# A change to a kernel

A Trainium2 kernel in raw Bass. Each change is traced through the code before it is run; then its result is given, and at the end why.

## The inputs

From the reference program:

~~~python
D_MODEL = 1024
BATCH = 1
SEQ = 256
DEPTH = 2
GRID_W = 64
CTX_LEN = 256
HEAD_DIM = 64
ATT_Q_HEADS = 8
ATT_KV_HEADS = 2
ATT_WINDOW = 128
ATT_BLOCK = 128
RET_HEADS = 4
RET_CHUNK = 128
RET_K_SCALE = HEAD_DIM ** -0.5
CONV_CH = 256
CONV_WIDTH = 31
ROPE_BASE = 10000.0
ROPE_FREQS = HEAD_DIM // 4
D_ATT = ATT_Q_HEADS * HEAD_DIM
D_RET = RET_HEADS * HEAD_DIM
D_MIX = D_ATT + D_RET + CONV_CH
ATT_KV_W = ATT_KV_HEADS * HEAD_DIM
C_ATT_K = 0
C_ATT_V = C_ATT_K + ATT_KV_W
C_RET_K = C_ATT_V + ATT_KV_W
C_RET_V = C_RET_K + D_RET
KV_COLS = C_RET_V + D_RET
C_ATT_Q = KV_COLS
C_RET_Q = C_ATT_Q + D_ATT
C_RET_G = C_RET_Q + D_RET
C_CONV = C_RET_G + D_RET
IN_COLS = C_CONV + 2 * CONV_CH
D_FF = 2816
N_EXPERTS = 8
TOP_K = 2
D_FF_EXPERT = 3584
N_DENSE = (DEPTH + 1) // 2
N_MOE = DEPTH // 2
EPS = 1e-6
NEG_INF = -1e30
kernel_name = 'hybrid_parallel_heads_dit_block'
~~~

The reference program's inputs, by name, type and shape:

~~~text
x: float32 [1, 256, 1024]
c: float32 [1, 1024]
ctx: float32 [1, 256, 1024]
c_ctx: float32 [1024]
ada_w: float32 [2, 1024, 6144]
ada_b: float32 [2, 6144]
norm1_w: float32 [2, 1024]
norm2_w: float32 [2, 1024]
w_in: float32 [2, 1024, 2304]
w_out: float32 [2, 1024, 1024]
q_norm_w: float32 [2, 64]
k_norm_w: float32 [2, 64]
attn_sink: float32 [2, 8]
ret_decay_f: float32 [2, 4]
ret_decay_b: float32 [2, 4]
ret_gn_w: float32 [2, 256]
conv_w: float32 [2, 31, 256]
conv_b: float32 [2, 256]
conv_ln_w: float32 [2, 256]
conv_ln_b: float32 [2, 256]
ffn_w_gate: float32 [1, 1024, 2816]
ffn_w_up: float32 [1, 1024, 2816]
ffn_w_down: float32 [1, 2816, 1024]
router_w: float32 [1, 1024, 8]
moe_w_gate: float32 [1, 8, 1024, 3584]
moe_w_up: float32 [1, 8, 1024, 3584]
moe_w_down: float32 [1, 8, 3584, 1024]
~~~

## The kernel

This version passes the check below. Parts that the changes do not touch are left out, as marked.

~~~python
from contextlib import ExitStack
import concourse.bass as bass
from concourse import mybir
ALU = mybir.AluOpType
ACT = mybir.ActivationFunctionType
AX = mybir.AxisListType
F32 = mybir.dt.float32
F32R = mybir.dt.float32r
I32 = mybir.dt.int32
P = 128
D_MODEL, SEQ, CTX_LEN, DEPTH = 1024, 256, 256, 2
HEAD_DIM, Q_HEADS, KV_HEADS, RET_HEADS = 64, 8, 2, 4
# ... lines 13 to 18 left out
NT = 2 * TT
C_K, C_V, C_RK, C_RV, C_Q, C_RQ, C_RG, C_CONV, IN_COLS = 0, 128, 256, 512, 768, 1280, 1536, 1792, 2304
# ... lines 21 to 53 left out
    part = np.arange(P)
# ... lines 55 to 97 left out
def build(nc, io, place):
    ctx = ExitStack()
    with ctx:
# ... lines 101 to 110 left out
        _, YS_t = phase(("gap_ys", TT * D_MODEL, F32), ("YS", 2 * D_MODEL, F32R))
# ... lines 112 to 156 left out
        bank = [ctx.enter_context(nc.psum_tensor(f"bank{i}", [P, 512], F32)) for i in range(8)]
        VB, AB, OB = bank[0:4], bank[4:7], bank[7]
        rows_bank = (OB, VB[3], VB[3])
# ... lines 160 to 162 left out
        ident = table("identity")
# ... lines 164 to 166 left out
        KB = 256
        raw_t, parts_t = phase(("raw", 32 * KB, F32), ("parts", 64 * KB, F32R))
        row_t = [None] * 3
        for group, row_kb in ((0, 92), (1, 27), (2, 27)):
            _, row_t[group] = phase((f"gap_row{group}", row_kb * KB, F32), (f"row{group}", SLICE, F32))
        _, RT_t = phase(("gap_RT", 76 * KB, F32), ("RT", 8 * KB, F32))
        _, more0_t, _, more1_t = phase(("gap_more0", 104 * KB, F32), ("more0", 8 * KB, F32), ("gap_more1", 8 * KB, F32), ("more1", 8 * KB, F32))
        _, PT_t = phase(("gap_PT", 64 * KB, F32), ("PT", 8 * KB, F32))
        _, CA0_t = phase(("gap_CA0", 92 * KB, F32), ("CA0", 2 * KB, F32))
        _, distance_t = phase(("gap_distance", 80 * KB, F32), ("distance", 4 * KB, F32))
        CBW = SEQ + CONV_WIDTH - 1
        (_, AD_t, CB_t, AKT, _, decay_t, SC_t, gb, _, VW_t, hTr_t, proj_t, QK_t, RO_t, ST_t, mask_t) = phase(
# ... lines 179 to 182 left out
        _, heads_t, _, hTf_t, _, xn_t = phase(
            ("gap_heads", 96 * KB, F32), ("heads", 8 * KB, F32), ("gap_hTf", 24 * KB, F32), ("hTf", 16 * KB, F32),
            ("gap_xn", 12 * KB, F32), ("xn", 16 * KB, F32))
        _, SG_t, YG_t, _, HFr_t, HF_t = phase(
            ("gap_sg", 88 * KB, F32), ("SG", 4 * KB, F32), ("YG", 4 * KB, F32), ("gap_hfr", 32 * KB, F32),
            ("HFr", 44 * KB, F32R), ("HF", 4 * KB, F32))
        _, XEr_t, HTr_t, SA_t, ACC_t, PA_t, XF_t, HE_t, SCAT_t, _, SGE_t, GBX = phase(
# ... lines 190 to 192 left out
        _, xnx_t = phase(("gap_xnx", 24 * KB, F32), ("xnx", 8 * KB, F32))
        _, hx0_t, _, hx1_t = phase(("gap_hx0", 88 * KB, F32), ("hx0", 4 * KB, F32), ("gap_hx1", 80 * KB, F32), ("hx1", 4 * KB, F32))
        _, hxc_t = phase(("gap_hxc", 72 * KB, F32), ("hxc", 8 * KB, F32))
# ... lines 196 to 209 left out
        PT = PT_t[:, :].rearrange("p (b k) -> p b k", b=4)
# ... lines 211 to 224 left out
        RT = RT_t[:, :].rearrange("p (b t n) -> p b t n", b=4, t=NT)
# ... lines 226 to 247 left out
        YS = YS_t[:, :].rearrange("p (two n) -> p two n", two=2)
# ... lines 249 to 255 left out
        rows_out, cols_full, vectors_full = sem("modulation_rows_ready"), sem("modulation_columns_full"), sem("vectors_full")
# ... lines 257 to 303 left out
        v_step, a_step, p_step = sem("vector_step"), sem("scalar_step"), sem("gpsimd_step")
# ... lines 305 to 331 left out
        def cols(w, a, b, k0=0, k1=KT):
            return w[k0 * P:k1 * P, a:b].rearrange("(k p) n -> p k n", p=P)
        IN_SLICES = [(C_Q, C_RQ), (0, 384), (384, 768), (C_RQ, C_CONV), (C_CONV, IN_COLS)]
        HALVES = ((0, KT // 2), (KT // 2, KT))
# ... lines 336 to 340 left out
        ADA_FIRST = [0, 2 * EARLY, 2 * EARLY + 2 * ADA_SLICES, 4 * ADA_SLICES]
# ... lines 342 to 344 left out
        def ada_item(layer, s, half, r):
            w = io["ada_w"][layer][:, s * SLICE:(s + 1) * SLICE].rearrange("(p k) n -> p k n", k=KT)
            k0, k1 = HALVES[half]
            order_in.append((True, len(adas)))
            adas.append((w[:, k0:k1, :], s, half, r))
# ... lines 350 to 358 left out
        for layer in range(DEPTH):
# ... lines 360 to 363 left out
            for a, b in IN_SLICES:
                for k0, k1 in HALVES:
                    split_item([cols(io["w_in"][layer], a, b, k0, k1)], k1 - k0, b - a, n % 2, (n + layer) % 2)
# ... lines 367 to 369 left out
            for h in range(2):
                for k0, k1 in HALVES:
                    split_item([cols(io["w_out"][layer], h * SLICE, (h + 1) * SLICE, k0, k1)],
                               k1 - k0, SLICE, n % 2, (n + layer) % 2)
# ... lines 374 to 413 left out
        def _(pe):
# ... lines 415 to 417 left out
            def open_v(name=None):
                n = n_v[0]
                n_v[0] += 1
                turn_v[0] = (turn_v[0] + 1) % ring_v[0]
                b = VB[turn_v[0]]
                if turn_v[0] in user_v:
                    pe.wait_ge(v_done, user_v[turn_v[0]] + 1)
                user_v[turn_v[0]] = n
                v_bank.append(b)
                if name:
                    job[name] = n
                return b
            def next_a(name, free, count):
                n = n_a[0]
                n_a[0] += 1
                i = n % len(AB)
                if i in user_a:
                    pe.wait_ge(*user_a[i])
                user_a[i] = (free, count)
                a_bank.append(AB[i])
                if name:
                    full[name] = n
                return AB[i]
            def open_a(name=None):
                d_a[0] += 1
                if name:
                    job[name] = d_a[0] - 1
                return next_a(name, a_done, d_a[0])
            def open_mix(layer, t, half):
                mixed[layer, t, half] = len(mixed) + 1
                return next_a(("mix", layer, t, half), mix_lo, len(mixed))
            def next_item():
                n = n_i[0]
                n_i[0] += 1
                _, k, width, _, s = items[n]
                pe.wait_ge(lo_ready, n + 1)
                hi, lo = (parts[:, s, i, 0:k * width].rearrange("p (k n) -> p k n", k=k) for i in range(2))
                return n, hi, lo
            def part_used(n, mm):
                n_u[0] += 1
                mm.then_inc(slot_used, 1)
                last_use[n] = (slot_used, n_u[0])
            def three(out, st, mv, start, stop):
# ... lines 461 to 466 stand in the diff
                n_h[0] += 1
                group = 0 if n < ADA_FIRST[1] else 1 if n < ADA_FIRST[2] else 2
                opening, closing = n == ADA_FIRST[group], n + 1 == ADA_FIRST[group + 1]
                _, s, half, r = adas[n]
                pe.wait_ge(raw_loaded[r], 16 * ada_loaded[n])
                w = ada_slot(r)
                b = rows_bank[group]
                c0 = COND_PAD - 2 * s
                for j in range(KT // 2):
                    mm = nc.tensor.matmul(b[32 * j:32 * j + 32, :], cond[:, half * KT // 2 + j, c0:c0 + 32], w[:, j, :],
                                          start=opening, stop=closing)
                mm.then_inc(ada_used, 1)
            def fold_rows(group):
                c0, c1 = ((0, 2 * EARLY), (0, ADA_COLS), (2 * EARLY, ADA_COLS))[group]
                fold = table("fold")[:, c0:c1]
                bias = table("bias_mixed" if group == 1 else "bias_same")[0:2 * ADA_SLICES, c0:c1]
                for j in range(SLICE // P):
                    out = OB[:, ADA_COLS * j + c0:ADA_COLS * j + c1]
                    nc.tensor.matmul(out, row[group][:, j * P:(j + 1) * P], fold, start=True, stop=False)
                    mm = nc.tensor.matmul(out, biasr[:, j * P:(j + 1) * P], bias, start=False, stop=True)
                mm.then_inc(cols_full, 1)
            def turn_vectors():
                after(small_in, 16 * N_COLUMNS)
                nc.tensor.transpose(OB[:, 96:96 + 2 * KT + 2], vrows[:, :], ident[0:2 * KT + 2, 0:2 * KT + 2])\
                    .then_inc(vectors_full, 1)
            def turn_normalized(streams, first_chunk=0, last_chunk=KT):
                if first_chunk == 0:
                    after(xn_ready, TT * len(streams))
                for kp, s in [(kp, s) for kp in range(KT // 2) for s in streams][first_chunk:last_chunk]:
                    b = open_v(("normalized", n_norm[0], kp, s)) if s == 0 else open_a(("normalized", n_norm[0], kp, s))
                    for kk in range(2):
                        for t in range(TT):
                            k = 2 * kp + kk
                            mm = nc.tensor.transpose(b[:, (kk * TT + t) * P:(kk * TT + t + 1) * P],
                                                     xn[:, s * TT + t, k * P:(k + 1) * P], ident)
                    mm.then_inc(v_full if s == 0 else a_full, 1)
                if last_chunk >= len(streams) * KT // 2:
                    n_norm[0] += 1
            def turn_stream(s):
                after(xn_ready, TT)
                for kp in range(KT // 2):
                    name = ("stream", s, kp)
                    b = open_v(name) if s else open_a(name)
                    for kk in range(2):
                        for t in range(TT):
                            k = 2 * kp + kk
                            src = xn[:, TT + t, k * P:(k + 1) * P] if s else xnx[:, t, k * P:(k + 1) * P]
                            mm = nc.tensor.transpose(b[:, (kk * TT + t) * P:(kk * TT + t + 1) * P], src, ident)
                    mm.then_inc(v_full if s else a_full, 1)
            def project_in(layer):
                for a, b_ in IN_SLICES[:-1]:
                    if a == C_RQ:
                        ring_v[0], turn_v[0] = 3, turn_v[0] % 3
                    tiles = range(NT) if layer == 0 or b_ <= C_Q else range(TT)
                    outs = [(open_v if t % 2 == 0 else open_a)(("in", layer, a, t)) for t in tiles]
                    for k0, k1 in HALVES:
                        n, hi, lo = next_item()
                        for t in tiles:
                            if a == C_Q and t % TT == 0:
                                after(h_lo, KT // 4)
                            if layer and t == TT and a == 0 and k0 == 0:
                                after(h_lo, KT // 2)
                            if layer and t == 1 and a == C_Q and k0:
                                turn_stream(1)
                            tok = slice(t * P, (t + 1) * P)
                            for k in range(k0, k1):
                                mm = three(outs[t][:, 0:b_ - a], (hTr[:, 0, k, tok], hTr[:, 1, k, tok]),
                                           (hi[:, k - k0, :], lo[:, k - k0, :]), k == 0, k == KT - 1)
                            if k1 == KT:
                                mm.then_inc(v_full if t % 2 == 0 else a_full, 1)
                        if k0 == 0:
                            part_used(n, mm)
                    last_use[n] = (a_full, n_a[0])
            def conv_slice(layer):
                cols_ = (SEQ + CTX_LEN) if layer == 0 else SEQ
                bank_ = VB[3]
                loaded, done = {}, 0
                for ct in range(2):
                    for half in (1, 0):
                        if done:
                            pe.wait_ge(conv_gone, CONV_OUTS * layer + done)
                        else:
                            pe.wait_ge(v_done, user_v[3] + 1)
                        done += 1
                        c0 = half * CONV_CH + ct * P
                        for k in range(KT):
                            if k // 4 not in loaded:
                                loaded[k // 4] = next_item()
                            n, hi, lo = loaded[k // 4]
                            mm = three(bank_[:, 0:cols_], (hi[:, k % 4, c0:c0 + P], lo[:, k % 4, c0:c0 + P]),
# ... lines 557 to 564 left out
            def turn_heads(layer):
                b = open_v(("taps", layer))
                for ct in range(2):
                    mm = nc.tensor.transpose(b[:, ct * 32:ct * 32 + CONV_WIDTH],
                                             convwr[:, ct * P:(ct + 1) * P], ident[0:CONV_WIDTH, 0:CONV_WIDTH])
# ... lines 570 to 572 left out
                for t in tiles_of(layer):
                    b = open_v()
                    for i, c in enumerate((C_RQ, C_RQ + P, C_RK, C_RK + P)):
                        mm = nc.tensor.transpose(b[:, i * P:(i + 1) * P], proj[:, t, c:c + P], ident)
                    mm.then_inc(v_full, 1)
            def turn_qk(layer):
                bk = OB
                for t in range(NT):
# ... lines 581 to 583 left out
                    if t in tiles_of(layer):
                        for r in range(4):
                            mm = nc.tensor.transpose(b[:, r * P:(r + 1) * P],
                                                     QK[:, t, 2 * r:2 * r + 2, :].rearrange("p h d -> p (h d)"), ident)
                        mm.then_inc(a_full, 1)
                    mm = nc.tensor.transpose(bk[:, t * P:(t + 1) * P],
                                             QK[:, t, 8:10, :].rearrange("p h d -> p (h d)"), ident)
                    mm.then_inc(att_done, 1)
            def states():
                b = open_v()
# ... lines 594 to 601 left out
            def retention(layer, conv):
                pieces = 1 if layer == 0 else 2
                def scores(s, h):
                    b = open_v(("decayed", layer, s, h))
# ... lines 606 to 612 left out
                def apply(s, h, outs):
                    pe.wait_ge(v_done, job[("decayed", layer, s, h)] + 1)
                    for it in range(TT):
                        for jt in range(TT):
                            mm = nc.tensor.matmul(outs[it][:, h * 64:(h + 1) * 64],
# ... lines 618 to 623 left out
                for s in ((0, 1) if layer == 0 else (0,)):
                    for _ in range(pieces):
# ... lines 626 to 628 left out
                    outs = [open_a(("inner", layer, s)), open_a()]
                    for h in range(RET_HEADS):
# ... lines 631 to 633 left out
                        for _ in range(pieces):
                            next(conv)
                        apply(s, h, outs)
                assert next(conv, None) is None
                turn_qk(layer)
                for t in range(TT):
                    b = open_v()
# ... lines 641 to 644 left out
            def turn_attended(layer, t):
                b = open_mix(layer, t, 0)
                for i in range(4):
                    c = C_Q + i * P
                    mm = nc.tensor.transpose(b[:, i * P:(i + 1) * P], proj[:, t, c:c + P], ident)
                mm.then_inc(a_full, 1)
            def attention(layer):
# ... lines 652 to 655 left out
                def scores(n):
                    t, r, g = its[n]
                    b = open_v()
                    k0 = 0 if t < TT else SEQ
                    nc.tensor.matmul(b[:, k0:2 * SEQ], AQT[64 * g:64 * g + 64, r, t, :], AKT[64 * g:64 * g + 64, k0:],
                                     start=True, stop=True).then_inc(v_full, 1)
                def turn(n):
# ... lines 663 to 665 left out
                    for kb in range(0 if t < TT else TT, NT):
                        mm = nc.tensor.transpose(b[:, kb * P:(kb + 1) * P], SC[:, n % 4, kb * P:(kb + 1) * P], ident)
                    mm.then_inc(a_full, 1)
                def values(n):
# ... lines 670 to 675 left out
                    for kb in range(first, NT):
                        mm = nc.tensor.matmul(OB[:, head * 64:(head + 1) * 64], PT[:, n % 4, kb * P:(kb + 1) * P],
# ... lines 678 to 681 left out
                for m in range(last + 2):
# ... lines 683 to 693 left out
                    if m < last:
                        for _ in range(ADA_ITEMS[layer][m]):
                            ada_product()
                    if m in range(CONV_TURN[layer], CONV_TURN[layer] + len(tiles_of(layer)) // 2):
                        turn_conv(layer, m - CONV_TURN[layer])
            def turn_conv(layer, pair):
                pe.wait_ge(tap_done, CONV_WIDTH * (layer + 1))
                pe.wait_ge(pool_tap, (CONV_WIDTH - 1) * (layer + 1))
                b = open_v()
                for i in range(TT):
                    for ct in range(2):
                        mm = nc.tensor.transpose(b[:, (2 * i + ct) * P:(2 * i + ct + 1) * P], CA[ct][:, pair, i * P:(i + 1) * P], ident)
                mm.then_inc(v_full, 1)
            def turn_rest(layer):
                after(act_mix)
                for t in order_of(layer):
                    b = open_mix(layer, t, 1)
                    for i in range(4):
                        c = C_RQ + i * P
                        mm = nc.tensor.transpose(b[:, i * P:(i + 1) * P], proj[:, t, c:c + P], ident)
                    mm.then_inc(a_full, 1)
            def spread_gate(group, streams):
                for s in streams:
                    for half in range(2):
                        b = open_a()
                        for i in range(4):
                            c = group * KT + half * 4 + i
                            mm = nc.tensor.matmul(b[:, i * P:(i + 1) * P], ada[:, c, s:s + 1].broadcast_to([P, P]), ident,
                                                  start=True, stop=True)
                        mm.then_inc(a_full, 1)
            def project_out(layer):
                tiles = order_of(layer)
                after(rows_out)
                ring_v[0] = len(VB)
                for half in range(2):
                    outs = {}
# ... lines 730 to 739 stand in the diff
                                           (hi[:, k - k0, :], lo[:, k - k0, :]), k == 0, k == KT - 1)
                            if k1 == KT:
                                mm.then_inc(v_full, 1)
                            if k0 == 0 and i == len(tiles) - 1:
                                part_used(n, mm)
                            if half == 0 and k0 == 0:
                                if i == 0:
                                    after(att_read)
                                    turn_attended(layer, tiles[-1])
                                if i == len(tiles) // 2 - 1:
                                    turn_rest(layer)
                                    fold_rows(layer + 1)
                            if half == 0 and k0 and i == 0:
                                after(mod2_ready)
                                spread_gate(2, (0, 1) if layer == 0 else (0,))
                                job[("gates", layer)] = d_a[0] - 1
                    last_use[n] = (v_full, n_v[0])
                    if layer:
                        spread_gate(5, (0,))
                        project_last()
                        break
                job[("mixed", layer)] = n_v[0]
            def routed_banks(t):
                return open_v(("turned_low", t)), open_a(("turned_high", t))
            def turn_routed(t, banks):
                after(xn_ready)
                signals = [down_half, down_done] * CREDIT if t else []
                for k in range(KT):
                    mm = nc.tensor.transpose(banks[k // 4][:, (k % 4) * P:(k % 4 + 1) * P], xn[:, t, k * P:(k + 1) * P], ident)
                    if k % 4 == 3:
                        mm.then_inc(a_full if k // 4 else v_full, 1)
                    elif signals:
                        mm.then_inc(signals.pop(), 1)
            def project_last():
                held = []
                for t in range(TT):
                    banks = routed_banks(0) if t else None
                    out = open_v()
                    tok = slice(t * P, (t + 1) * P)
                    for k in range(KT):
                        if t == 0 and k % 4 == 0:
                            held.append(next_item())
                        if t and k == 6:
                            turn_routed(0, banks)
                        n, hi, lo = held[k // 4]
                        mm = three(out[:, :], (hTr[:, 0, k, tok], hTr[:, 1, k, tok]), (hi[:, k % 4, :], lo[:, k % 4, :]),
                                   k == 0, k == KT - 1)
                        if t and k == 3:
                            part_used(n, mm)
                    mm.then_inc(v_full, 1)
                last_use[n] = (v_full, n_v[0])
            def open_second(s):
                return [(open_a if kp % 2 else open_v)(("second", s, kp)) for kp in range(KT // 2)]
            def turn_second(s, banks):
                after(xn_ready, TT)
                for kp, b in enumerate(banks):
                    for kk in range(2):
                        for t in range(TT):
                            k = 2 * kp + kk
                            mm = nc.tensor.transpose(b[:, (kk * TT + t) * P:(kk * TT + t + 1) * P],
                                                     xn[:, s * TT + t, k * P:(k + 1) * P], ident)
                    mm.then_inc(a_full if kp % 2 else v_full, 1)
            def first_hidden():
                turn_second(1, open_second(1))
# ... lines 804 to 809 stand in the diff
                        for k in range(KT):
                            if half == 0 and k % (KT // 2) == 0:
                                after(h_lo, KT // 4)
                            mm = three(b[:, c], (hi[:, k, half * P:(half + 1) * P], lo[:, k, half * P:(half + 1) * P]),
                                       (hTr[:, 0, k, c], hTr[:, 1, k, c]), k == 0, k == KT - 1)
                        if s == 0:
                            mm.then_inc(v_full if half else a_full, 1)
                        elif half == 0:
                            turn_second(0, x_banks)
                last_use[n] = (v_full, n_v[0])
            def down_order(f0, f1, tiles):
                if f1 == HALF_FF:
                    return [(f, t) for t in tiles for f in range(f0, f1)]
                return [(f, t) for f in range(f0, f1) for t in tiles]
            def dense_ffn():
                first_hidden()
                for p0 in range(0, FF_TILES, HALF_FF):
                    for f in range(max(p0, 1), p0 + HALF_FF):
                        n, hi, lo = next_item()
                        for half in range(2):
                            b = open_a(("gate", f)) if half == 0 else open_v(("up", f))
                            c0 = half * P
                            for k in range(KT):
                                mm = three(b[:, :], (hi[:, k, c0:c0 + P], lo[:, k, c0:c0 + P]),
                                           (hTr[:, 0, k, :], hTr[:, 1, k, :]), k == 0, k == KT - 1)
                            mm.then_inc(a_full if half == 0 else v_full, 1)
                        last_use[n] = (v_full, n_v[0])
                    if p0 == 0:
                        spread_gate(5, (0, 1))
                        gate_rows_out = d_a[0]
                    if p0:
                        turn_vectors()
                    for half in range(2 if p0 == 0 else 1):
                        outs = [open_v() for _ in range(NT)]
                        for f0, f1 in ff_split:
# ... lines 845 to 849 left out
                            for f, t in down_order(f0, f1, range(NT)):
                                tok = slice(t * P, (t + 1) * P)
                                mm = three(outs[t][:, :], (HFr[:, 0, f, tok], HFr[:, 1, f, tok]),
                                           (hi[:, f - f0, :], lo[:, f - f0, :]), f == 0, f == HALF_FF - 1)
                                if f == HALF_FF - 1:
                                    mm.then_inc(v_full, 1)
                            if f1 < HALF_FF:
                                part_used(n, mm)
                            else:
                                last_use[n] = (v_full, n_v[0])
                held = []
                for s in range(2):
                    outs = [open_v() for _ in range(TT)]
                    for j, (f0, f1) in enumerate(ff_split):
                        if s == 0:
                            held.append(next_item())
                        n, hi, lo = held[j]
                        if s and f1 == HALF_FF:
                            turn_stream(0)
                        for f, t in down_order(f0, f1, range(TT)):
                            tok = slice((s * TT + t) * P, (s * TT + t + 1) * P)
                            mm = three(outs[t][:, :], (HFr[:, 0, f, tok], HFr[:, 1, f, tok]),
                                       (hi[:, f - f0, :], lo[:, f - f0, :]), f == 0, f == HALF_FF - 1)
                            if f == HALF_FF - 1:
                                mm.then_inc(v_full, 1)
                        if s and f1 < HALF_FF:
                            part_used(n, mm)
                    last_use[n] = (v_full, n_v[0])
            def routing():
                banks = routed_banks(1)
                b = open_v()
# ... lines 881 to 887 stand in the diff
                        mm = nc.tensor.matmul(b[:, t * N_EXPERTS:(t + 1) * N_EXPERTS], hTf[:, k, t * P:(t + 1) * P],
                                              routw[:, k, :],
                                              start=(k == 0), stop=(k == KT - 1))
# ... lines 891 to 896 stand in the diff
                nc.tensor.matmul(b[:, 8:16], table("ones"), chosen[:, 0, :], start=True, stop=False)
                nc.tensor.matmul(b[:, 8:16], table("before"), chosen[:, 1, :], start=False, stop=True)
                nc.tensor.matmul(b[:, 16:24], table("ones"), chosen[:, 0, :], start=True, stop=False)
                nc.tensor.matmul(b[:, 16:24], table("ones"), chosen[:, 1, :], start=False, stop=True).then_inc(v_full, 1)
            def experts(part):
                G, U, Y, T, M = bank[0], bank[1], bank[2:4], bank[4:6], bank[6:8]
                s0 = part * N_EXPERTS * EF_SLICES
                e0, j0 = part * N_EXPERTS, part * N_EXPERTS
                def gather(i, j):
                    pe.wait_ge(scatter_read, i * 8 + (4 * e0 + 1 + 4 * max(j - 1, 0)))
                    for k in range(KT):
                        for t in range(TT):
                            mm = nc.tensor.matmul(M[k // 4][:, (k % 4) * P:(k % 4 + 1) * P], xn[:, t, k * P:(k + 1) * P],
                                                  PA[:, t, bass.ds(i * 2 + j, 1), :].rearrange("p e s -> p (e s)"),
                                                  start=(t == 0), stop=(t == TT - 1))
                        if k % 4 == 3:
                            mm.then_inc(gather_full, 1)
                def scatter(i, ee, t):
                    if t == 0:
                        pe.wait_ge(st_ready, i * 2 + (e0 + ee + 1))
                        pe.wait_ge(y_ready, i * 4 + (2 * (e0 + ee) + 2))
                    for h in range(2):
                        if t:
                            pe.wait_ge(scatter_read, i * 8 + (4 * (e0 + ee) + 1 + h + 1))
                        for part_ in range(2):
                            mm = nc.tensor.matmul(M[h][:, :], SCAT[:, ee % 2, t * P:(t + 1) * P],
                                                  YS[:, part_, h * 512:(h + 1) * 512], start=part_ == 0, stop=part_ == 1)
                        mm.then_inc(scatter_full, 1)
                def turn_places():
                    pe.wait_ge(places, 2 * part + 2)
                    for q in range(PAIRS):
                        b = (T + M)[q]
                        for e in range(2):
                            for t in range(TT):
                                mm = nc.tensor.transpose(b[:, (e * TT + t) * P:(e * TT + t + 1) * P], PA[:, t, 2 * q + e, :], ident)
                        mm.then_inc(places_full, 1)
                def pair(i, opening, closing=False):
                    def weights(n):
                        pe.wait_ge(lo_ready, i * PAIR_ITEMS + (BASE + part * PAIRS * PAIR_ITEMS + n + 1))
                        return [parts[:, n % PARTS, j, :].rearrange("p (k n) -> p k n", n=SLICE) for j in range(2)]
                    def gate_or_up(g, n, b, half_used, full):
                        if g or not opening:
# ... lines 939 to 944 stand in the diff
                                k = 4 * half + kk
                                x = XEr[:, g // EF_SLICES, :, k, :]
                                mm = three(b[:, :], (x[:, 0, :], x[:, 1, :]), (hi[:, kk, :], lo[:, kk, :]), k == 0, k == KT - 1)
                            mm.then_inc(full if half else half_used, 1)
                    def turn(g):
                        pe.wait_ge(up_read, i * PAIR_SLICES + (s0 + g + 1))
                        if g >= 2 or not opening:
                            pe.wait_ge(ht_ready, i * PAIR_SLICES + (s0 + g - 1))
                        for j in range(4):
                            mm = nc.tensor.transpose(T[g % 2][:, j * P:(j + 1) * P], HE[:, g % 2, j * P:(j + 1) * P], ident)
                        mm.then_inc(h_turned, 1)
                    def down(g, n, halves=(0, 1), closing=False):
                        pe.wait_ge(ht_ready, i * PAIR_SLICES + (s0 + g + 1))
                        for half in halves:
                            hi, lo = (v.rearrange("p (j h) n -> p j h n", h=2) for v in weights(n + half))
                            for h in range(2):
                                for jj in range(2):
                                    j = 2 * half + jj
                                    x = HTr[:, g % 2, :, j * P:(j + 1) * P]
                                    mm = three(Y[h][:, :], (x[:, 0, :], x[:, 1, :]), (hi[:, jj, h, :], lo[:, jj, h, :]),
                                               g % EF_SLICES == 0 and j == 0, g % EF_SLICES == EF_SLICES - 1 and j == 3)
                                if closing and half and h == 0:
                                    mm.then_inc(y_left, 1)
                            mm.then_inc(down_done if half else down_half, 1)
                    n = 0
                    for g in range(PAIR_SLICES):
                        gate_or_up(g, n, G, gate_half, gate_full)
                        if g == 1 and opening:
                            pe.wait_ge(places_read, PAIRS * (part + 1))
                        if g >= 1:
                            turn(g - 1)
                        if g == 5:
                            gather(i, 1)
                        gate_or_up(g, n + 2, U, up_half, up_full)
                        n += 4
                        if g == 0 and opening:
                            turn_places()
                        if g in (1, 2) and not opening:
                            scatter(i, -1, g - 1)
                        if g in (EF_SLICES + 1, EF_SLICES + 2):
                            scatter(i, 0, g - EF_SLICES - 1)
                        if g >= 1 and not (closing and g == PAIR_SLICES - 1):
                            down(g - 1, n)
                            n += 2
                    if closing:
                        down(PAIR_SLICES - 2, n, (0,))
                        turn(PAIR_SLICES - 1)
                        down(PAIR_SLICES - 2, n, (1,))
                        down(PAIR_SLICES - 1, n + 2, closing=True)
                    else:
                        turn(PAIR_SLICES - 1)
                        gather(i, 2)
                        down(PAIR_SLICES - 1, n)
                def scatter_last():
                    e = N_EXPERTS - 1
                    pe.wait_ge(st_ready, e0 + e + 1)
                    for h in range(2):
                        pe.wait_ge(y_ready, 2 * (e0 + e) + h + 1)
                        for t in range(TT):
                            for part_ in range(2):
                                mm = nc.tensor.matmul((T if t else M)[h][:, :], SCAT[:, e % 2, t * P:(t + 1) * P],
                                                      YS[:, part_, h * 512:(h + 1) * 512], start=part_ == 0, stop=part_ == 1)
# ... lines 1007 to 1012 stand in the diff
                for i in range(1, PAIRS):
                    pair(i, False, i == PAIRS - 1)
                scatter_last()
            after(tables_in, 16)
            for layer in range(DEPTH):
                streams = (0, 1) if layer == 0 else (0,)
                if layer == 0:
                    after(cond_ready)
                    for i in range(2 * EARLY):
                        ada_product()
                        if i:
                            turn_normalized((0, 1), i - 1, i)
                    after(bias_in, 16)
# ... lines 1026 to 1032 stand in the diff
                turn_heads(layer)
                next(conv), next(conv)
                states()
                next(conv), next(conv)
                retention(layer, conv)
                attention(layer)
                project_out(layer)
                if layer == 0:
                    dense_ffn()
            routing()
            experts(0)
            after(most_ready)
            over = pe.value_load(mosti[0:1, 0:1], min_val=0, max_val=SEQ)
            with pe.If(over > P):
                experts(1)
        @block.sync
        def _(sp):
            sp.dma_start(cload[:, 0, :], io["c"].rearrange("b (p k) -> (b p) k", k=KT)).then_inc(c_in, 16)
            sp.dma_start(cload[:, 1, :], io["c_ctx"].rearrange("(p k) -> p k", k=KT)).then_inc(c_in, 16)
            sp.dma_start(const[:, :], io["shape_tables"][:, 0:nconst]).then_inc(tables_in, 16)
            sp.dma_start(X[:, 0:TT, :], io["x"].rearrange("b (t p) n -> p (b t) n", p=P)).then_inc(x_in, 16)
            sp.dma_start(X[:, TT:NT, :], io["ctx"].rearrange("b (t p) n -> p (b t) n", p=P)).then_inc(x_in, 16)
            holder = [None] * (RAW + 2)
            for is_ada, n in order_in:
                s = adas[n][3] if is_ada else items[n][3]
                if is_ada and s == RAW:
                    sp.wait_ge(conv_full, CONV_OUTS * (1 if n < ADA_FIRST[2] else 2))
                if holder[s] is not None:
                    was_ada, before = holder[s]
                    sp.wait_ge(ada_used if was_ada else lo_ready, before + 1)
                holder[s] = (is_ada, n)
                if is_ada:
                    sp.dma_start(ada_slot(s), adas[n][0]).then_inc(raw_loaded[s], 16)
                    continue
                srcs, k, width, _, _ = items[n]
# ... lines 1068 to 1111 left out
        def _(act):
# ... lines 1113 to 1122 left out
            def split_to(stop):
                while n_hi[0] < stop:
                    n = n_hi[0]
                    n_hi[0] += 1
                    _, k, width, r, s = items[n]
                    act.wait_ge(raw_loaded[r], 16 * split_loaded[n])
                    if holders[s] is not None:
# ... lines 1130 to 1204 left out
            def attention(layer, base):
# ... lines 1206 to 1219 left out
                for m in range(last + 1):
                    if m < last:
                        after(negm_ready)
                        for n in (2 * m, 2 * m + 1):
                            t, r, g = its[n]
                            head, turn = g * 4 + r, (n // 8) % 2
                            k0 = 0 if t < TT else SEQ
                            nc.scalar.activation(SC[:, n % 4, k0:], SC[:, n % 4, k0:], ACT.Exp, bias=negm[:, turn, head:head + 1],
# ... lines 1228 to 1231 left out
                    if m >= 1:
                        for n in (2 * m - 2, 2 * m - 1):
                            k0 = 0 if its[n][0] < TT else SEQ
# ... lines 1235 to 1237 left out
                            copy_out(PT[:, n % 4, k0:], b[:, k0:])
# ... lines 1239 to 1250 left out
            def experts(part):
                G, Y, T, M = bank[0], bank[2:4], bank[4:6], bank[6:8]
                s0, e0, j0 = part * N_EXPERTS * EF_SLICES, part * N_EXPERTS, part * N_EXPERTS
                def gathered(i, j):
                    act.wait_ge(gather_full, i * 4 + (2 * (j0 + j) + 1))
                    for k in range(4):
                        ins = nc.scalar.activation(XF[:, k, :], M[0][:, k * P:(k + 1) * P], ACT.Identity,
# ... lines 1258 to 1270 left out
                def pair(i, opening, closing=False):
                    def turned(g):
                        act.wait_ge(h_turned, i * PAIR_SLICES + (s0 + g + 1))
                        if g >= 2 or not opening:
                            act.wait_ge(down_done, i * PAIR_SLICES + (s0 + g - 1 + CREDIT))
                        nc.scalar.activation(HTr[:, g % 2, 0, :], T[g % 2][:, :], ACT.Copy).then_inc(ht_hi, 1)
                    if not opening:
# ... lines 1278 to 1282 left out
                    for g in range(PAIR_SLICES):
                        split_expert(i, n, part)
                        act.wait_ge(gate_full, i * PAIR_SLICES + (s0 + g + 1))
                        if g >= 2 or not opening:
                            act.wait_ge(up_read, i * PAIR_SLICES + (s0 + g - 1))
                        nc.scalar.activation(SGE[:, g % 2, :], G[:, :], ACT.Silu).then_inc(gate_read, 1)
# ... lines 1289 to 1296 left out
                        if g == 0 and opening:
                            for q in range(PAIRS):
                                act.wait_ge(places_full, PAIRS * part + q + 1)
                                nc.scalar.activation(SA[:, 2 * q:2 * q + 2, :], (T + M)[q][:, :].rearrange("p (e n) -> p e n", e=2),
# ... lines 1301 to 1312 left out
            for layer in range(DEPTH):
# ... lines 1314 to 1347 left out
                for s, (a, b_) in enumerate(IN_SLICES[:-1]):
# ... lines 1349 to 1444 left out
        def _(pool):
# ... lines 1446 to 1497 left out
        def _(dve):
# ... lines 1499 to 1503 left out
            def split_to(stop):
                while n_lo[0] < stop:
                    n = n_lo[0]
                    n_lo[0] += 1
                    _, k, width, r, s = items[n]
# ... lines 1509 to 1527 left out
            def ada_columns(group):
                s0, s1 = ((0, EARLY), (0, ADA_SLICES), (EARLY, ADA_SLICES))[group]
                after(cols_full)
                step(nc.vector.tensor_copy(ada[:, :, :].rearrange("p (s j) r -> p j s r", s=ADA_SLICES)[:, :, s0:s1, :],
                                           OB[:, 0:96].rearrange("p (j s r) -> p j s r", s=ADA_SLICES, r=2)[:, :, s0:s1, :]))
            def vectors():
                after(vectors_full)
                step(nc.vector.tensor_copy(vcols[:, :], OB[:, 96:96 + 2 * KT + 2]))
# ... lines 1536 to 1655 left out
            def projections(layer):
                W = first["in", layer]
                for n, (a, b_) in enumerate(IN_SLICES[:-1]):
# ... lines 1659 to 1692 left out
            def retention(layer, base):
                tiles = tiles_of(layer)
                next_tap = [0]
                def early_taps(count):
# ... lines 1697 to 1699 left out
                    for _ in range(count):
# ... lines 1701 to 1732 left out
                nc.vector.tensor_copy(AKT, OB[:, :]).then_inc(att_read, 1)
# ... lines 1734 to 1769 left out
            def attention(layer, base):
# ... lines 1771 to 1775 left out
                for m in range(last + 2):
                    if m < last:
                        r, turn = its[2 * m][1], (m // 4) % 2
                        k0 = 0 if its[2 * m][0] < TT else SEQ
                        for n in (2 * m, 2 * m + 1):
                            t, _, g = its[n]
# ... lines 1782 to 1785 left out
                            nc.vector.tensor_tensor_reduce(SC[:, n % 4, k0:], b[:, k0:], mask[:, t % TT, k0:], 1.0, 3 * BIG_NEG,
# ... lines 1787 to 1797 left out
                    if m >= READOUT[layer]:
                        for _ in range(2 if layer else 1):
# ... lines 1800 to 1806 left out
                    if m % 4 == 1 and m >= 5:
# ... lines 1808 to 1813 left out
                        tt(proj[:, tile, C_Q:C_RQ].rearrange("p (h d) -> p h d", d=HEAD_DIM), OB[:, :].rearrange("p (h d) -> p h d", d=HEAD_DIM),
                           per_group(rsum[:, turn, :], HEAD_DIM), ALU.mult).then_inc(att_read, 1)
                assert next(rest, None) is None and next(norm, None) is None
# ... lines 1817 to 1903 left out
            def experts(part):
                U, Y, T, M = bank[1], bank[2:4], bank[4:6], bank[6:8]
                comb = top[:, 5, :, :]
                s0, e0, j0 = part * N_EXPERTS * EF_SLICES, part * N_EXPERTS, part * N_EXPERTS
                def gathered(i, j):
                    dve.wait_ge(gather_full, i * 4 + (2 * (j0 + j) + 2))
                    for k in range(4, KT):
                        ins = nc.vector.tensor_scalar(XF[:, k, :], M[1][:, (k - 4) * P:(k - 3) * P], scl[:, 1, k, 0:1],
# ... lines 1912 to 1927 left out
                def add_scattered(i, ee, t):
                    for h in range(2):
# ... lines 1930 to 1932 left out
                        nc.vector.scalar_tensor_tensor(acc, M[h][:, :], share[:, ee % 2, t:t + 1], acc, ALU.mult, ALU.add)\
                            .then_inc(scatter_read, 1)
                def pair(i, opening, closing=False):
# ... lines 1936 to 1938 left out
                    if not opening:
# ... lines 1940 to 1944 left out
                    if not opening:
                        scatter_row(i, 0)
                    n = PARTS
                    for g in range(PAIR_SLICES):
                        split_expert(i, n, part)
                        if g == 1 and opening:
# ... lines 1951 to 1960 left out
                        if g >= 2 or not opening:
                            dve.wait_ge(h_turned, i * PAIR_SLICES + (s0 + g - 1))
                        tt(HE[:, g % 2, :], U[:, :], SGE[:, g % 2, :], ALU.mult).then_inc(up_read, 1)
                        if g in (1, 2) and not opening:
# ... lines 1965 to 1983 left out
                def last_out(e):
# ... lines 1985 to 1989 left out
                    for h in range(2):
                        c = slice(h * 512, (h + 1) * 512)
                        for t in range(TT):
                            n += 1
                            dve.wait_ge(scatter_full, n)
                            ins = nc.vector.scalar_tensor_tensor(ACC[:, t, c], (T if t else M)[h][:, :], share[:, e % 2, t:t + 1],
# ... lines 1996 to 2009 left out
                assert next(placing, None) is None
# ... lines 2011 to 2129 left out
~~~

## The check

Each version is built for the chip and then run in the instruction-level simulator with its race detector on. The run must end, and the outputs must be finite and agree with the reference within bounds. A version can fail by a data race, a semaphore race, a deadlock, NaN or inf, wrong values, a read of memory that it has not written, or a refusal by the build. The simulator fills memory that was never written with NaN and refuses most reads of bytes that still belong to an earlier tile.

## Change 1, to the kernel above

~~~diff
--- before.py
+++ after.py
@@ -461,6 +461,9 @@
                 nc.tensor.matmul(out, st[0], mv[0], start=start, stop=False)
                 nc.tensor.matmul(out, st[0], mv[1], start=False, stop=False)
                 return nc.tensor.matmul(out, st[1], mv[0], start=False, stop=stop)
+            def keep_busy(out, n):
+                for _ in range(n):
+                    nc.tensor.matmul(out, ident, ident, start=True, stop=True)
             n_h = [0]
             def ada_product():
                 n = n_h[0]
@@ -730,10 +733,12 @@
                     for k0, k1 in HALVES:
                         n, hi, lo = next_item()
                         for i, t in enumerate(tiles):
+                            if t not in outs:
+                                outs[t] = open_v()
+                            if half == 0 and k0 == 0 and i == 0:
+                                keep_busy(outs[t][:, 0:P], 11 if layer else 8)
                             if half == 0:
                                 pe.wait_ge(mix_lo, mixed[layer, t, k0 // 4])
-                            if t not in outs:
-                                outs[t] = open_v()
                             tok = slice(t * P, (t + 1) * P)
                             for k in range(k0, k1):
                                 mm = three(outs[t][:, :], (hTr[:, 0, k, tok], hTr[:, 1, k, tok]),
@@ -804,6 +809,7 @@
                 n, hi, lo = next_item()
                 x_banks = open_second(0)
                 outs = [open_a(("gate", 0)), open_v(("up", 0))]
+                keep_busy(outs[0][:, 0:P], 12)
                 for s in (1, 0):
                     c = slice(s * SEQ, (s + 1) * SEQ)
                     for half, b in enumerate(outs):
@@ -881,7 +887,9 @@
                 after(router_in, 16)
                 for t in range(TT):
                     if t:
+                        keep_busy(b[:, P:2 * P], 8)
                         turn_routed(1, banks)
+                        keep_busy(b[:, P:2 * P], 6)
                     pe.wait_ge(v_done, job[("turned_low", t)] + 1)
                     pe.wait_ge(a_done, job[("turned_high", t)] + 1)
                     for k in range(KT):
@@ -891,6 +899,7 @@
                 mm.then_inc(v_full, 1)
                 job["routed"] = n_v[0]
                 b = open_v()
+                keep_busy(b[:, P:2 * P], 11)
                 after(mask_ready)
                 chosen = top[:, 0, :, :]
                 nc.tensor.matmul(b[:, 0:8], table("before"), chosen[:, 0, :], start=True, stop=True)
@@ -939,6 +948,8 @@
                             pe.wait_ge(gate_read if b is G else up_read, i * PAIR_SLICES + (s0 + g))
                         for half in range(2):
                             hi, lo = weights(n + half)
+                            if g == 0 and b is G and opening and not (part or half):
+                                keep_busy(G[:, 0:P], 8)
                             if g % EF_SLICES == 0 and b is G:
                                 pe.wait_ge(xe_ready, i * 4 + (2 * (j0 + g // EF_SLICES) + half + 1))
                             for kk in range(4):
@@ -1007,6 +1018,8 @@
                             mm.then_inc(scatter_full, 1)
                 pe.wait_ge(v_done, n_v[0])
                 pe.wait_ge(a_done, d_a[0])
+                if not part:
+                    keep_busy(M[0][:, 0:P], 5)
                 pe.wait_ge(places, 2 * part + 1)
                 gather(0, 0)
                 pair(0, True)
@@ -1026,7 +1039,9 @@
                     after(rows_out)
                     fold_rows(0)
                     turn_vectors()
+                    keep_busy(OB[:, 3 * P:4 * P], 7)
                     turn_normalized((0, 1), KT - 1, KT)
+                    keep_busy(OB[:, 3 * P:4 * P], 11)
                 project_in(layer)
                 conv = conv_slice(layer)
                 next(conv), next(conv)
~~~

### Trace

**Step 1. The hunks.**
- H1: new `keep_busy(out, n)`, which issues n matmuls `ident`×`ident` into `out` with `start=True, stop=True`. No semaphore.
- H2 (`project_out`): `open_v()` moves above the `mix_lo` wait; filler into `outs[t][:, 0:P]` on the first tile.
- H3 (`first_hidden`): 12 fillers into `outs[0][:, 0:P]`, an AB bank.
- H4 (`routing`): fillers into `b[:, P:2P]` around `turn_routed(1, banks)`.
- H5 (`routing`): 11 fillers into the second `b[:, P:2P]`, before `after(mask_ready)`.
- H6 (`gate_or_up`): 8 fillers into `G[:, 0:P]` = bank[0].
- H7 (`experts`): 5 fillers into `M[0][:, 0:P]` = bank[6].
- H8 (layer 0 start): 7 and 11 fillers into `OB[:, 384:512]` = bank[7].

**Step 2. H1.** The output is [128,128] fp32, 512 bytes per partition, inside one bank. `ident` is a [128,128] slice of `const`, already a plain matmul operand in `spread_gate`. `after(tables_in, 16)` heads the PE program, so it is loaded. The Trainium skill, "PSUM — Partial Sum Buffer", states three things used below. A first matmul clears the written-bits of the whole bank in the quadrants it writes, but not the data. Two engines on one bank and quadrant at once collide even at disjoint columns, raising a hardware error. Matmuls start and complete in program order. Each filler therefore needs at least two tests: no open accumulation group in its bank, and no other engine in its bank.

**Step 3. H2.** `open_v` waits `v_done >= user+1` for the previous holder, then the filler runs. The real group opens at k == 0 with `start=True` over all 512 columns, after the filler. Can the earlier `v_done` wait deadlock? PE issues nothing between the two waits except fillers, so swapping them removes no increment that either depends on. One more question: `ring_v[0] = len(VB)` lets `open_v` return VB[3], which doubles as `rows_bank` and the conv bank. `after(rows_out)` stands at the top of `project_out`, above both positions. The conv bank was drained before attention through `conv_gone` and later work, and nothing there moves relative to `mix_lo` of a tile whose mix follows attention. Closed by `after(rows_out)`.

**Step 4. H3.** `open_a(("gate", 0))` waits on `user_a[i]`. The AB ring has 3 banks. `open_second(1)` takes AB[j] and AB[j+1], `open_second(0)` takes AB[j+2] and AB[j], and the gate takes AB[j+1], after its reader's `a_done`. It is distinct from both `x_banks` A banks. The real groups run s=1 on columns 256:512, then s=0 on 0:256, each with start at k == 0, so the s=0 group overwrites the filler. The bank is signalled full only at s == 0. No hazard.

**Step 5. H4.** At t=0 the router group writes `b[:, 0:8]` over k=0..7 and stops. At t=1 the fillers clear the bits, the data in 0:8 stays, and the t=1 group starts on 8:16 with `start=(k == 0)`. `banks[0]` and `b` come from consecutive `open_v` calls, so they are different banks. `v_full` for `b` follows the t loop, so DVE has not entered the bank yet. The PE-owned bank is safe.

**Step 6. H5.** A fresh `open_v` with its `v_done` wait comes first. All fillers precede the groups on 0:8, 8:16 and 16:24, each opened with `start=True`. DVE enters after `.then_inc(v_full, 1)` on the last matmul.

**Step 7. H7 and H6.** H7 sits after `pe.wait_ge(v_done, n_v[0])` and `pe.wait_ge(a_done, d_a[0])`, so all V and A jobs are read. Bank[6] is AB[2]. Mix jobs, freed through `mix_lo`, were waited on in `project_out`. `gather(0, 0)` then rewrites M[0] columns 0:128 with `start=(t == 0)`. H6 writes bank[0] = VB[0], covered by the same `v_done` wait. With g=0 and half=0 it precedes k=0, whose start overwrites all 512 columns. ACT reads G only after `gate_full`. Both hold.

**Step 8. H8, first filler.** The PE order is:
1. `fold_rows(0)` writes `OB[:, ADA_COLS*j + c0 : ADA_COLS*j + c1]`, and its last matmul does `mm.then_inc(cols_full, 1)`.
2. `turn_vectors()` waits `small_in`, then transposes into `OB[:, 96:114]` with `.then_inc(vectors_full, 1)`.
3. Seven fillers write `OB[:, 384:512]`, all 128 partitions, with no wait.

On DVE, `ada_columns` does `after(cols_full)` and copies `OB[:, 0:96]`. `vectors` does `after(vectors_full)` and copies `OB[:, 96:114]`.

Does anything order the fillers after the `vectors` read? The filler is the next PE instruction after the transpose that raises `vectors_full`. DVE is released by that increment and reads bank 7 while PE issues seven matmuls into bank 7. No printed wait lies between them. The columns are disjoint (96:114 against 384:512), but the bank and all four quadrants are shared, which step 2 names as a collision.

**Step 9. A test of step 8 against the existing code.** In the passing version the transpose of `turn_vectors` also writes bank 7 after `cols_full`, with only `small_in` waited. If DVE read `OB[:, 0:96]` directly on `cols_full`, that would be the same pattern. The DVE call order of `ada_columns(0)` and `vectors()` is left out. If `vectors()` comes first, or a `vectors_full` wait precedes the copy, both DVE reads follow the last PE write and the old code has no overlap. The existence of the passing pair therefore does not close step 8. In either order, the DVE read released by `vectors_full` is unordered against the new fillers.

**Step 10. H8, second filler.** `turn_normalized((0, 1), 7, 8)` handles the pair (kp=3, s=1) through `open_a`, which waits only on an ACT `a_done` count. `xn_ready` is waited only for `first_chunk == 0`. The 11 fillers after it have no printed edge from DVE's OB copies either. They carry the same suspicion, later in time.

Are values at risk? Group 0 rows in OB were read before `after(rows_out)`. The fold groups are closed. Columns 384:512 are next written by `turn_qk` at t=3. The data in 0:114 is not touched, so the fault is the bank conflict alone.

**Step 11. Weighing.** H2 to H7 each sit behind a wait that gives PE the bank and outside any open group. H8 places PE writes in bank 7 directly behind the increment that sends DVE into that bank. The bytes are disjoint, so a detector working on byte ranges would stay silent and the version would pass. The Trainium skill does not say at what grain the simulator checks. The printed lines show an unordered PE write and DVE read in one bank and quadrant, and this is the first new access the program executes. The forecast is a PSUM bank conflict at `keep_busy(OB[:, 3 * P:4 * P], 7)`.

Verdict before the run: it fails with a data race (chance of passing: 45 in 100).

### Result

The version failed with a data race.

~~~text
PsumBankConflict: PSUM bank conflict (core 0): DVE READ(bank7) and the earlier PE WRITE(bank7) both use PSUM bank 7, partitions 0-31, and nothing orders them: the earlier instruction is PE instruction #76 and engine DVE is only synchronized with PE instructions through #69.
Prior Instruction I-141 :  PE Matmult out=[dt.float32@bank7_set+384:[[512, 128], [1, 128]]] in=[dt.float32@const_set:[[856, 128], [1, 128]], dt.float32@const_set:[[856, 128], [1, 128]]] start_tensor_calc=True stop_tensor_calc=True tile_size=(128, 128) tile_position=(0, 0) 
Current Instruction I-20348 : DVE TensorCopy wait:S[vectors_full]>=1 out=[dt.float32@vcols_set:[[18, 128], [1, 18]]] in=[dt.float32@bank7_set+96:[[512, 128], [1, 18]]]  update:S[vector_step]++1
~~~

## Trying a fix

Step 8 found it: PE #76 is the last of seven fillers, I-20348 the `vectors` copy, synchronized only through PE #69. Step 10's eleven are not named. Both are moved to a bank PE holds: the chunk's own after `open_a`, then `outs[0]`.

~~~diff
--- before.py
+++ after.py
@@ -493,9 +493,10 @@
                 nc.tensor.transpose(OB[:, 96:96 + 2 * KT + 2], vrows[:, :], ident[0:2 * KT + 2, 0:2 * KT + 2])\
                     .then_inc(vectors_full, 1)
-            def turn_normalized(streams, first_chunk=0, last_chunk=KT):
+            def turn_normalized(streams, first_chunk=0, last_chunk=KT, busy=0):
                 if first_chunk == 0:
                     after(xn_ready, TT * len(streams))
                 for kp, s in [(kp, s) for kp in range(KT // 2) for s in streams][first_chunk:last_chunk]:
                     b = open_v(("normalized", n_norm[0], kp, s)) if s == 0 else open_a(("normalized", n_norm[0], kp, s))
+                    keep_busy(b[:, 0:P], busy)
                     for kk in range(2):
                         for t in range(TT):
@@ -523,4 +524,6 @@
                     tiles = range(NT) if layer == 0 or b_ <= C_Q else range(TT)
                     outs = [(open_v if t % 2 == 0 else open_a)(("in", layer, a, t)) for t in tiles]
+                    if layer == 0 and a == C_Q:
+                        keep_busy(outs[0][:, 0:P], 11)
                     for k0, k1 in HALVES:
                         n, hi, lo = next_item()
@@ -1040,7 +1043,5 @@
                     fold_rows(0)
                     turn_vectors()
-                    keep_busy(OB[:, 3 * P:4 * P], 7)
-                    turn_normalized((0, 1), KT - 1, KT)
-                    keep_busy(OB[:, 3 * P:4 * P], 11)
+                    turn_normalized((0, 1), KT - 1, KT, 7)
                 project_in(layer)
                 conv = conv_slice(layer)
~~~

Both filler runs leave bank 7 and follow the waits of `open_a` and `open_v`, which return a bank whose last reader has finished. The transposes and the projection's first matmul then overwrite columns 0:128 before the bank is signalled full. No wait or increment is added, so counts stay and no deadlock arises. The remaining risk is another filler whose bank is guarded by a left-out line, such as `VB[3]` in `project_out`, which this early failure would have hidden. Chance of passing: 88 in 100.

The patched version passed the check.

The run confirms that no filler in the two new places conflicts with another engine's access; the patched version was not run on a chip. The patch cures the fault. It gives up the fillers' early place: the seven now follow the wait in `open_a`, and the eleven follow those of the projection's opened banks. That the banks which `open_a` and `open_v` return are free rests on left-out lines, the readers that raise `a_done` and `v_done`. A wait before the fillers for both DVE copies out of `OB`, those of `ada_columns(0)` and `vectors()`, would be another mend.

## Why change 1 failed

The rule comes from the Trainium skill, "PSUM — Partial Sum Buffer": two engines in one bank and quadrant at once collide even at disjoint columns.

Before the change the copy was safe because the transpose in `turn_vectors` was the last PE write to OB before it, and the copy waited on that write. The lines that order the later PE writes to OB behind the copy are left out.

A chip would be harmed where the two overlap (not run): that page reports an error status and mostly wrong data for the colliding reader, here `vcols`.

The trace in hindsight. Step 8 decided it and holds. The result settles step 11's doubt: for two engines in one PSUM bank the checker works by bank and quadrant, not by byte range. Step 9's doubt closes too: had DVE read `OB[:, 0:96]` on `cols_full` alone, that read would have been unordered against the transpose in bank 7, and the version before the change would not have passed. Step 10's second filler is not named in the message and was not run alone in bank 7. Step 10 errs where it takes untouched bytes to mean that no values are at risk: the bytes stored in 0:114 stay, but on a chip a colliding read can return wrong data.

Steps 3, 4 and 7 rested partly on left-out lines: the conv bank's release, the reader behind `a_done`, and the code that raises `mix_lo`. The patched version keeps those fillers and drew no report in the simulator.

To carry over. When a filler matmul is added, list every other engine's access to its PSUM bank in the quadrants it writes, not only to its columns. For each one, find the wait that orders it before or after the filler, above all when the filler follows the increment that releases a reader into that bank.
